# A change to a kernel

A Trainium2 kernel in raw Bass. Each change is traced through the code before it is run; then its result is given, and at the end why.

## The inputs

From the reference program:

~~~python
D_MODEL = 1024
BATCH = 1
SEQ = 512
DEPTH = 1
ATTN_GROUPS = ((128, 1), (512, 4), (2048, 16))
ATTN_HEADS_PER_GROUP = 8
ATTN_HEAD_DIM = 64
ATTN_BLOCK = 128
N_ATTN_HEADS = len(ATTN_GROUPS) * ATTN_HEADS_PER_GROUP
ATTN_QKV_WIDTH = 3 * N_ATTN_HEADS * ATTN_HEAD_DIM
ATTN_OUT = ATTN_HEADS_PER_GROUP * ATTN_HEAD_DIM
GLA_HEADS = 4
GLA_DK = D_MODEL // 2
GLA_DV = D_MODEL
GLA_HK = GLA_DK // GLA_HEADS
GLA_HV = GLA_DV // GLA_HEADS
GLA_GATE_RANK = 16
GLA_TAU = 16.0
GLA_CHUNK = 64
D_FF = 4 * D_MODEL
N_BRANCHES = 2
EPS = 1e-6
_IN_SIZES = (ATTN_QKV_WIDTH, GLA_DK, GLA_DK, GLA_DV, GLA_DV, GLA_GATE_RANK, N_BRANCHES * D_MODEL)
D_IN = sum(_IN_SIZES)
_IN_OFFSETS = tuple(int(v) for v in np.cumsum(_IN_SIZES)[:-1])
DEPTH_2 = 2
HEAD_DIM = 64
A_Q_HEADS = 8
A_KV_HEADS = 2
A_GROUP = A_Q_HEADS // A_KV_HEADS
A_WINDOW = 128
A_BLOCK = 128
B_HEADS = 8
GRID_W = 64
NA_KH = 8
NA_KW = 16
RET_HEADS = 8
RET_DK = D_MODEL // RET_HEADS
RET_DV = 2 * D_MODEL // RET_HEADS
def setup_inputs(seed=0):
    out = dict(first_inputs(seed))
    for name, value in second_inputs(seed + 1).items():
        if name != "x":
            out[name + "_2"] = value
    return out
def setup_inputs(seed=0):
    import zlib
    import numpy as np
    out = dict(_drawn_inputs(seed))
    spreads = {}
    factors = {'norm1_g': 2.944,
     'attn_q_norm_g': 8.0,
     'attn_k_norm_g': 8.0,
     'gla_gate_bias': 3.038,
     'gla_out_norm_g': 6.776,
     'branch_gate_bias': 3.499,
     'norm2_g': 2.709,
     'attn_norm_e_2': 8.0,
     'q_norm_a_2': 8.0,
     'k_norm_a_2': 8.0,
     'sink_a_2': 4.782,
     'q_norm_b_2': 8.0,
     'k_norm_b_2': 8.0,
     'rpb_b_2': 38.458,
     'ret_norm_o_2': 4.055,
     'ret_gn_o_2': 27.605,
     'mlp_norm_2': 2.72}
    for name, (base, spread) in spreads.items():
        noise = np.random.default_rng([zlib.crc32(name.encode()), seed]).standard_normal(out[name].shape)
        drawn = base * np.exp(spread * noise) if base else spread * noise
        out[name] = __import__('jax').numpy.asarray(drawn.astype(out[name].dtype))
    for name, factor in factors.items():
        out[name] = (out[name] * factor).astype(out[name].dtype)
    return out
~~~

## The kernel

This version passes the check below. Parts that the changes do not touch are left out, as marked.

~~~python
from contextlib import ExitStack
import concourse.bass as bass
from concourse import mybir
F32 = mybir.dt.float32
F32R = mybir.dt.float32r
ALU = mybir.AluOpType
ACT = mybir.ActivationFunctionType
AX = mybir.AxisListType
P = 128
SEQ = 512
D = 1024
KD = D // P
NT = SEQ // P
# ... lines 14 to 17 left out
NEG = -1.0e30
E = 64
# ... lines 20 to 38 left out
    def up(self):
        self.n += 1
        return self.n + self.loop
# ... lines 42 to 46 left out
        prev = None
        for spec, part in todo:
# ... lines 49 to 87 left out
    gla = [[[("gla", h, i), ("gla", h, i + 1)] for i in range(0, 12, 2)] for h in range(4)]
# ... lines 89 to 138 left out
def build(nc, a, out, units, steps):
    with ExitStack() as ctx:
# ... lines 141 to 154 left out
        ident = sb("ident", [P, P])
        ones = sb("ones", [P, P])
# ... lines 157 to 161 left out
        arena = sb("arena", [P, 17000])
        squares = stage[:, 0, :]
        psum = ctx.enter_context(nc.psum_tensor("psum", [P, 8, 512], F32))
        MB = psum[:, 7, :]
# ... lines 166 to 174 left out
        dve_step, act_step = sem("dve_step"), sem("act_step")
# ... lines 176 to 180 left out
        NORMS = [("l1", "norm1_g", 0), ("ff0", "norm2_g", 0), ("l2", "attn_norm_e_2", 0), ("ff1", "mlp_norm_2", 0),
# ... lines 182 to 188 left out
        HALVINGS = (64, 32, 16, 8, 4, 2, 1)
        ARENA = 17000
        UNIT_OF = {s[:4]: u for u, s in enumerate(units)}
        XB = psum[:, 6, :]
        at = [0]
        def place(*shape):
            n = 1
            for d in shape:
                n *= d
            v = arena[:, at[0]:at[0] + n]
            at[0] += n
            assert at[0] <= ARENA, at[0]
            if len(shape) == 2:
                v = v.rearrange("p (a b) -> p a b", a=shape[0])
            return v
        r_q, r_k = [place(SEQ) for _ in range(2)], [place(SEQ) for _ in range(2)]
        r_v = [place(NT, 2 * P) for _ in range(2)]
        r_g = [place(2, SEQ) for _ in range(2)]
        r_dist, r_exp = place(7 * P), place(7 * P)
        r_decay = [place(7 * P) for _ in range(2)]
        r_a = place(NT, SEQ)
        r_y, r_sq = place(2, SEQ), place(2, SEQ)
        r_rstd = place(SEQ)
        r_lg, r_lt = place(16), place(16)
        r_sums, r_mean = place(2, NT), place(NT)
# ... lines 214 to 220 left out
        for _ in range(2):
            d_q.append(place(GROUPS, SEQ))
            d_k.append(place(GROUPS, SEQ))
            d_v.append(place(NT, GROUPS * P))
        d_bias = place(512)
        d_p = [place(512) for _ in range(2)]
        d_pt = [place(512) for _ in range(2)]
        d_heads = place(NT, 8 * E)
        d_pick = place(P)
        at[0] = 0
        mixed = place(KD, SEQ)
        def gla_head_places():
            return place(SEQ), place(SEQ), place(NT, 2 * P), place(2, SEQ)
        gate1_at = at[0]
        g_head = [gla_head_places()]
# ... lines 236 to 246 stand in the diff
        tri = sb("tri", [P, P])
        g_mask = sb("g_mask", [P, 6, 32])
        pick_ready, mask_sums, mask_copied, mask_ready = (sem("pick_ready"), sem("mask_sums"), sem("mask_copied"),
                                                          sem("mask_ready"))
        up_in, pa_ones, lg_pe, lg_ln, lg_done = sem("up_in"), sem("pa_ones"), sem("lg_pe"), sem("lg_ln"), sem("lg_done")
        gl_b_pe, gl_b, gl_d, gl_e, gl_f = sem("gl_b_pe"), sem("gl_b"), sem("gl_d"), sem("gl_e"), sem("gl_f")
        gl_level, gl_a, gl_kt_pe, gl_kt = sem("gl_level"), sem("gl_a"), sem("gl_kt_pe"), sem("gl_kt")
        gl_upd, gl_state, gl_pv, gl_o = sem("gl_upd"), sem("gl_state"), sem("gl_pv"), sem("gl_o")
        gl_sq, gl_sum, gl_rstd, gl_out = sem("gl_sq"), sem("gl_sum"), sem("gl_rstd"), sem("gl_out")
        at[0] = 0
        e_q, e_k, e_k2, e_v = place(4, SEQ), place(SEQ), place(SEQ), place(NT, P)
        near_bias = place(8, 256)
        near_first, near_last = place(8, 192), place(8, 192)
        n_q, n_k = [place(SEQ) for _ in range(2)], [place(SEQ) for _ in range(2)]
        n_v = [place(NT, P) for _ in range(2)]
        win_dist, win_bias = place(3 * P), [place(3 * P) for _ in range(2)]
        heads = place(NT, 8 * E)
        e_p = [place(3 * P) for _ in range(3)]
        e_pt = [place(3 * P) for _ in range(2)]
        sinks, sinks_neg = place(8), place(8)
# ... lines 267 to 277 left out
        for h in range(HEADS):
            r = slice(64 * (h % 2), 64 * (h % 2) + 64)
            buf = (h // 2) % 2
            for n in range(NT):
                lo = max(n - 1, 0)
                w0, w1 = (n + 1 - lo) * P, 32 * (n + 1)
                items.append(dict(run="dil", h=h, n=n, lo=lo, w0=w0, w1=w1, width=w0 + 2 * w1, scale=E ** -0.5, sink=None,
                                  bank=2 + len(items) % 3, q=d_q[buf][r].rearrange("p g (j l) -> p g j l", j=4),
# ... lines 286 to 289 left out
        for h in range(HEADS):
            r = slice(64 * (h % 2), 64 * (h % 2) + 64)
            keys = e_k if h // 4 == h % 2 else e_k2
            for n in range(NT):
                lo, hi = max(n - 1, 0), min(n + 2, NT)
# ... lines 295 to 301 left out
        for h in range(HEADS):
            r = slice(64 * (h % 2), 64 * (h % 2) + 64)
            p = h // 2
            for n in range(NT):
                lo, hi = max(P * n - 64, 0), min(P * n + 192, SEQ)
# ... lines 307 to 309 left out
                items.append(dict(
                    run="near", h=h, width=hi - lo, scale=E ** -0.5,
                    segments=[(0, len(items) % 3, n_q[p % 2][r, P * n:P * n + P], n_k[p % 2][r, lo:hi], bias[:, h, :])],
                    blocks=[(rows[i], v[rows[i], (n + i) % NT, :]) for i in range(2)], sink=None, at=64 if n == 0 else 0,
# ... lines 314 to 318 left out
        GL = 8
# ... lines 320 to 333 left out
        def _(sp):
            def load(u, more=0, block=None):
# ... lines 336 to 339 left out
                src = a["packed"][u] if block is None else a["packed"][bass.ds(block, 1)].rearrange("a p c -> (a p) c")
# ... lines 341 to 364 left out
        def _(pool):
# ... lines 366 to 446 left out
        def _(act):
# ... lines 448 to 454 left out
            def continue_with(u, more=0):
# ... lines 456 to 459 left out
                if kind == "head":
                    nc.scalar.activation(t, s, ACT.Square).then_inc(head_sq, 1)
                    act.wait_ge(head_sum, HEADU[u] + 1)
                    nc.scalar.activation(t, XB, ACT.Ln, bias=eps, scale=1.0 / 64).then_inc(act_step, 1)
                    act.wait_ge(act_step, chain.up())
                    nc.scalar.activation(t, t, ACT.Exp, scale=-0.5).then_inc(head_rstd, 1)
                if kind in GATES:
                    if kind == "silu":
                        nc.scalar.activation(t, s, ACT.Abs).then_inc(gate_abs, 1)
                    else:
# ... lines 470 to 472 left out
                        nc.scalar.activation(s, s, ACT.Relu, scale=-1.0, bias=b).then_inc(gate_abs, 1)
                    act.wait_ge(gate_abs, GATEU[u] + 1)
                    nc.scalar.activation(t, t, ACT.Exp, scale=-1.0).then_inc(act_step, 1)
                    act.wait_ge(act_step, chain.up())
                    nc.scalar.activation(t, t, ACT.Ln, bias=1.0).then_inc(gate_ln, 1)
                if kind == "up":
                    nc.scalar.activation(t, s, ACT.Square).then_inc(act_step, 1)
                    act.wait_ge(act_step, chain.up())
                    nc.scalar.copy(first_operand[0][:, which, :], t).then_inc(up_hi, 1)
            def gate(u):
                t = tmp[:, u % 2, :]
                act.wait_ge(gate_log, GATEU[u] + 1)
                nc.scalar.activation(t, t, ACT.Exp, scale=1.0 if units[u][0] == "silu" else -1.0).then_inc(gate_exp, 1)
            def decay(h):
                act.wait_ge(ret_exp, h + 1)
                nc.scalar.activation(r_decay[h % 2], r_exp, ACT.Exp).then_inc(ret_decay, 1)
            def ret(h, part):
                if part == 3:
# ... lines 491 to 493 left out
                    for i in range(2):
                        nc.scalar.activation(r_sq[:, i, :], psum[:, 4 + i, :], ACT.Square).then_inc(ret_sq, 1)
                    if h + 1 < HEADS:
                        decay(h + 1)
                if part == 4:
                    act.wait_ge(ret_var, h + 1)
                    nc.scalar.activation(r_rstd, MB, ACT.Ln, bias=const[:, 1:2], scale=1.0 / (2 * P)).then_inc(act_step, 1)
                    act.wait_ge(act_step, chain.up())
                    nc.scalar.activation(r_rstd, r_rstd, ACT.Exp, scale=-0.5).then_inc(ret_rstd, 1)
            def rates():
# ... lines 504 to 507 left out
                nc.scalar.activation(r_lt, r_lg, ACT.Abs).then_inc(act_step, 1)
                act.wait_ge(act_step, chain.up())
                nc.scalar.activation(r_lt, r_lt, ACT.Exp, scale=-1.0).then_inc(act_step, 1)
                act.wait_ge(act_step, chain.up())
                nc.scalar.activation(r_lt, r_lt, ACT.Ln, bias=1.0).then_inc(rate_ready, 1)
                decay(0)
            def att(run, s, k=0):
# ... lines 515 to 518 left out
                if 0 <= i < count:
# ... lines 520 to 529 left out
                    else:
                        w = SEQ if run == "dil" else 256 if run == "near" else P * len(it["values"])
                        nc.scalar.copy(pt[:, 0:w], psum[:, 5, 0:w]).then_inc(att_copy, 1)
                if s < count:
                    g = at + s
                    it = items[g]
                    at_ = it.get("at", 0)
                    p = it["p"][g % len(it["p"])][:, at_:at_ + it["width"]]
# ... lines 538 to 541 left out
                    if it["sink"] is not None:
                        h = it["sink"]
                        nc.scalar.activation(c[:, 2:3], sinks[:, h:h + 1], ACT.Exp, bias=c[:, 0:1])
                    nc.scalar.activation(p, p, ACT.Exp, bias=c[:, 0:1], accum_out=c[:, 1:2]).then_inc(att_exp, 1)
# ... lines 546 to 548 left out
            def heads_out(half, i):
# ... lines 550 to 552 left out
                hi = (second_operand if half < 0 else first_operand)[0]
                o, src = hi[:, n, :], psum[:, 2 + n % 2, :]
                if half > 0:
                    o, src = o.rearrange("p (r c) -> p c r", r=8), src.rearrange("p (c r) -> p c r", r=8)
                if half < 0:
                    o, src = o.rearrange("p (n i j) -> p n j i", n=NT, j=4), src.rearrange("p (n j i) -> p n j i", n=NT, j=4)
                nc.scalar.copy(o, src).then_inc(out_hi, 1)
                if half < 0 and i == 3:
                    act.wait_ge(out_lo, 3)
# ... lines 562 to 568 stand in the diff
                nc.scalar.activation(l, psum[:, 2 + t, :], ACT.Abs).then_inc(act_step, 1)
                act.wait_ge(act_step, chain.up())
                nc.scalar.activation(l, l, ACT.Exp, scale=-1.0).then_inc(act_step, 1)
                act.wait_ge(act_step, chain.up())
                nc.scalar.activation(l, l, ACT.Ln, bias=1.0).then_inc(lg_ln, 1)
            def gla(h, part):
                if part == 0:
                    act.wait_ge(gl_b_pe, h + 1)
# ... lines 577 to 594 stand in the diff
                if part == 10:
                    act.wait_ge(gl_pv, h + 1)
                    for i in range(2):
                        nc.scalar.copy(g_head[h % 2][i], psum[:, 4 + i, :]).then_inc(gl_o, 1)
# ... lines 599 to 605 stand in the diff
                    nc.scalar.activation(g_b, g_b, ACT.Exp, scale=-0.5).then_inc(gl_rstd, 1)
            def bias():
                act.wait_ge(dist_pool, 1)
                nc.scalar.activation(win_dist, win_dist, ACT.Abs).then_inc(dist_abs, 1)
            def nothing(*_):
                pass
            PARTS = {"ret": ret, "att": att, "heads_out": heads_out, "bias": bias, "lg": lg, "gla": gla, "mask": nothing}
            def static(name):
# ... lines 614 to 619 left out
                    act.dma_start(sinks, a["sink_a_2"].partition_broadcast(P)).then_inc(sink_in, 16)
                    act.dma_start(near_bias, a["near_bias"].rearrange("p (h k) -> p h k", h=HEADS)).then_inc(rpb_in, 16)
                last = first(NORMS[ORDER[name] + 1][0]) - KD
                for u, prev, parts in steps[name]:
                    if u is not None:
                        split_hi(u + 2)
                    if u == steps[name][0][0]:
# ... lines 627 to 637 stand in the diff
                        gate(prev)
            def normed_hi(n, k):
                if n:
                    act.wait_ge(posted, first(NORMS[n][0]) - KD + k + 1)
                else:
                    act.wait_ge(x_in[k], 16)
                _, name, k0 = NORMS[n]
                nc.scalar.activation(normed(n)[0][:, k, :], x[:, k, :], ACT.Copy,
                                     scale=gain(name, k0 + k)).then_inc(norm_hi, 1)
            def square(n, k):
                if k >= 2:
                    act.wait_ge(norm_sum, KD * n + k - 1)
                nc.scalar.activation(tmp[:, k % 2, :], x[:, k, :], ACT.Square).then_inc(norm_sq, 1)
# ... lines 651 to 658 left out
            def norm(n):
                act.wait_ge(norm_total, n + 1)
                nc.scalar.activation(rstd, MB, ACT.Ln, bias=eps, scale=1.0 / D).then_inc(act_step, 1)
                act.wait_ge(act_step, chain.up())
                nc.scalar.activation(rstd, rstd, ACT.Exp, scale=-0.5).then_inc(norm_rstd, 1)
            def ff_block(b, f, n, following=None):
                for j in range(17):
                    if j < 16 and not (following == len(NORMS) and j >= 14):
                        split_hi_ff(b, j + 2, f * 16)
                    if j == 0 and n is not None:
# ... lines 669 to 671 left out
                    if following is not None:
# ... lines 673 to 704 left out
        def _(dve):
            chain = Count()
            def split_lo(u, more=0, kt=KD):
                dve.wait_ge(hi_done, u + 1 + more)
                dve.tensor_tensor(wlo[:, u % 4, 0:kt, :], raw[:, u % 4, 0:kt, :], whi[:, u % 4, 0:kt, :].bitcast(F32),
                                  ALU.subtract).then_inc(lo_done, 1)
            def gate_logarithm(u):
                s, t = stage[:, u % 2, :], tmp[:, u % 2, :]
                dve.wait_ge(gate_ln, GATEU[u] + 1)
                if units[u][0] == "silu":
                    dve.scalar_tensor_tensor(out=t, in0=s, scalar=0.0, in1=t, op0=ALU.min,
                                             op1=ALU.subtract).then_inc(gate_log, 1)
                else:
                    dve.tensor_tensor(t, s, t, ALU.add).then_inc(gate_log, 1)
            def evacuate(u, f=0):
# ... lines 720 to 724 left out
                if kind == "up":
                    dve.scalar_tensor_tensor(out=s, in0=g, scalar=0.0, in1=rstd, op0=ALU.max,
                                             op1=ALU.mult).then_inc(evacuated, 1)
                else:
# ... lines 729 to 735 left out
                    dve.tensor_tensor(s, g, r, ALU.mult).then_inc(evacuated, 1)
            def post(u, f=0):
                kind, _, _, _, _, j = units[u]
# ... lines 739 to 741 left out
                if kind == "copy":
                    which, h = j
                    scale = float(P) ** -0.5 if which in ("k", "gq") else 1.0
# ... lines 745 to 752 left out
                    dve.scalar_tensor_tensor(out=o, in0=g[rows_, :], scalar=scale, in1=rstd[rows_, :], op0=ALU.mult,
                                             op1=ALU.mult).then_inc(posted, 1)
# ... lines 755 to 805 left out
                if kind == "head":
# ... lines 807 to 824 left out
                    if layer == "a" and which == "k":
# ... lines 826 to 829 left out
                        ins = dve.tensor_copy(e_k2[64:128, :], e_k[0:64, :])
# ... lines 831 to 838 left out
                if kind == "up":
                    hi, lo = first_operand
# ... lines 841 to 849 left out
            def rates():
                dve.wait_ge(rate_ready, 1)
                dve.scalar_tensor_tensor(out=r_lg, in0=r_lg, scalar=0.0, in1=r_lt, op0=ALU.min,
                                         op1=ALU.subtract).then_inc(dve_step, 1)
                dve.wait_ge(dve_step, chain.up())
                dve.tensor_scalar(r_lt, r_lg, -1.0, None, ALU.mult).then_inc(dve_step, 1)
                dve.wait_ge(dve_step, chain.up())
                decay(0)
            def ret(h, part):
                if part < 2:
                    for j in (2 * part, 2 * part + 1):
# ... lines 861 to 863 left out
                        dve.tensor_tensor(r_a[:, j, :], psum[:, 2 + j % 2, :],
                                          r_decay[h % 2][:, (3 - j) * P:(3 - j) * P + SEQ], ALU.mult).then_inc(ret_a, 1)
                if part == 3:
                    dve.wait_ge(ret_sq, 2 * h + 2)
                    dve.tensor_tensor(r_sq[:, 0, :], r_sq[:, 0, :], r_sq[:, 1, :], ALU.add).then_inc(ret_total, 1)
                if part == 4:
# ... lines 870 to 873 left out
                    for i in range(2):
                        y = r_y[:, i, :]
                        j = 2 * (h % 4) + i
                        dve.scalar_tensor_tensor(out=y, in0=psum[:, 4 + i, :], scalar=gain("ret_gn_o_2", 2 * h + i), in1=r_rstd,
                                                 op0=ALU.mult, op1=ALU.mult).then_inc(ret_read, 1)
                        dve.wait_ge(ret_read, 2 * h + i + 1)
                        dve.tensor_tensor(y, y, r_g[h % 2][:, i, :], ALU.mult).then_inc(dve_step, 1)
# ... lines 881 to 883 left out
                        dve.tensor_tensor(hlo[:, j, :], y, hhi[:, j, :].bitcast(F32), ALU.subtract).then_inc(ret_out, 1)
                if part == 2 and h + 1 < HEADS:
                    decay(h + 1)
            def att(run, s, k=0):
# ... lines 888 to 891 left out
                def softmax():
# ... lines 893 to 896 left out
                    if run == "win" and s % NT == 0:
# ... lines 898 to 900 left out
                        dve.tensor_scalar(win_bias[h % 2], win_dist, -2.0 ** -(h + 1), None, ALU.mult).then_inc(dve_step, 1)
# ... lines 902 to 909 left out
                    if run == "dil":
                        w0, w1, b = it["w0"], it["w1"], it["bank"]
                        dve.scalar_tensor_tensor(out=p[:, 0:w0], in0=psum[:, b, 0:w0], scalar=it["scale"],
                                                 in1=d_bias[:, 256 - w0:256], op0=ALU.mult, op1=ALU.add)
                        o, src = [v.rearrange("p (g l) -> p g l", g=2) for v in
                                  (p[:, w0:w0 + 2 * w1], psum[:, b, w0:w0 + 2 * w1])]
                        later = d_bias[:, 256:512].rearrange("p (g l) -> p g l", g=2)[:, :, P - w1:P]
                        ins = dve.scalar_tensor_tensor(out=o, in0=src, scalar=it["scale"], in1=later,
# ... lines 918 to 920 left out
                    for c0, b, q, k, bias in it["segments"] if run != "dil" else []:
                        w = k.shape[1]
                        ins = dve.scalar_tensor_tensor(out=p[:, c0:c0 + w], in0=psum[:, 2 + b, 0:w], scalar=it["scale"],
                                                       in1=bias, op0=ALU.mult, op1=ALU.add)
                    ins.then_inc(att_sm, 1)
# ... lines 926 to 928 left out
                    if it["sink"] is None:
# ... lines 930 to 935 left out
                def normalise():
# ... lines 937 to 941 left out
                    if it["sink"] is not None:
                        dve.tensor_tensor(c[:, 2:3], den, c[:, 2:3], ALU.add).then_inc(dve_step, 1)
# ... lines 944 to 948 left out
                    dve.tensor_scalar(it["out"], MB[:, 0:E], c[:, 3:4], None, ALU.mult).then_inc(att_o, 1)
# ... lines 950 to 955 left out
            def heads_out(half, i):
                n = max(4 * half, 0) + i
                dve.wait_ge(out_hi, out_index(half, i) + 1)
                hi, lo = second_operand if half < 0 else first_operand
                o, src, top = lo[:, n, :], psum[:, 2 + n % 2, :], hi[:, n, :].bitcast(F32)
                if half > 0:
                    o, top = [v.rearrange("p (r c) -> p c r", r=8) for v in (o, top)]
                    src = src.rearrange("p (c r) -> p c r", r=8)
                if half < 0:
                    o, top = [v.rearrange("p (n i j) -> p n j i", n=NT, j=4) for v in (o, top)]
                    src = src.rearrange("p (n j i) -> p n j i", n=NT, j=4)
                dve.tensor_tensor(o, src, top, ALU.subtract).then_inc(out_lo, 1)
            def mask():
                dve.wait_ge(mask_sums, 1)
                dve.memset(d_bias[:, 0:384], 0.0)
                ins = dve.tensor_scalar(d_bias[:, 384:512], psum[:, 2, 0:P], -NEG, NEG, ALU.mult, ALU.add)
# ... lines 972 to 1006 stand in the diff
                        dve.wait_ge(gl_pv, h)
                    else:
                        dve.memset(g_a, 0.0).then_inc(dve_step, 1)
                        dve.wait_ge(dve_step, chain.up())
                    dve.tensor_copy(g_a[0:64, :, 64:128], psum[0:64, 3, 0:256].rearrange("p (c t) -> p c t", c=NT))
                    for j in range(2):
                        ins = dve.tensor_copy(g_a[64 * j:64 * j + 32, :, 64 * j + 32:64 * j + 64],
# ... lines 1014 to 1031 stand in the diff
                        if step == 3:
                            dve.tensor_tensor(g_small[:, 0:3, :], g_small[:, 0:3, :], g_small[:, 3:6, :], ALU.add)\
                               .then_inc(dve_step, 1)
                            src = 1
                        else:
                            dve.tensor_tensor(g_small[:, 0, :], g_small[:, 0, :], g_small[:, src, :], ALU.add)\
                               .then_inc(dve_step, 1)
                            src += 1
                        dve.wait_ge(dve_step, chain.up())
                    for j in range(4):
                        s_ = slice(32 * j, 32 * j + 32)
                        ins = dve.tensor_copy(g_a[s_, :, s_], g_small[s_, 0, :].rearrange("p (c t) -> p c t", c=NT))
                    ins.then_inc(gl_a, 1)
# ... lines 1045 to 1057 stand in the diff
                    for i in range(2):
                        y = g_head[h % 2][i]
                        j = 2 * h + i
                        dve.scalar_tensor_tensor(out=y, in0=y, scalar=gain("gla_out_norm_g", i), in1=g_b,
                                                 op0=ALU.mult, op1=ALU.mult).then_inc(dve_step, 1)
                        dve.wait_ge(dve_step, chain.up())
                        dve.tensor_tensor(y, y, r[:, i, :], ALU.mult).then_inc(dve_step, 1)
# ... lines 1065 to 1067 left out
                        dve.tensor_tensor(ulo[:, j, :], y, uhi[:, j, :].bitcast(F32), ALU.subtract).then_inc(gl_out, 1)
            def bias():
                dve.wait_ge(sink_in, 16)
                dve.tensor_scalar(sinks_neg, sinks, -1.0, None, ALU.mult).then_inc(dve_step, 1)
                dve.wait_ge(dve_step, chain.up())
            PARTS = {"ret": ret, "att": att, "heads_out": heads_out, "bias": bias, "lg": lg, "gla": gla, "mask": mask}
            def static(name):
                if name == "l3":
                    rates()
                last = first(NORMS[ORDER[name] + 1][0]) - KD
                for u, prev, parts in steps[name]:
                    if u == steps[name][1][0]:
                        dve.wait_ge(norm_rstd, ORDER[name] + 1)
                    if prev is not None:
# ... lines 1082 to 1095 stand in the diff
                        PARTS[part[0]](*part[1:])
                    if late:
                        post(prev)
            def normed_lo(n, k):
                _, name, k0 = NORMS[n]
                hi, lo = normed(n)
                dve.wait_ge(norm_hi, KD * n + k + 1)
                dve.scalar_tensor_tensor(out=lo[:, k, :], in0=x[:, k, :], scalar=gain(name, k0 + k),
                                         in1=hi[:, k, :].bitcast(F32), op0=ALU.mult,
                                         op1=ALU.subtract).then_inc(norm_lo, 1)
            def add_squares(n, k):
# ... lines 1107 to 1109 left out
                else:
                    dve.wait_ge(norm_sum, KD * n + k)
                    dve.tensor_tensor(squares, squares, tmp[:, k % 2, :], ALU.add).then_inc(norm_sum, 1)
# ... lines 1113 to 1120 left out
            def ff_block(b, f, n, following=None):
                for j in range(17):
                    if j == 1 and n is not None:
# ... lines 1124 to 1128 left out
                    if j:
                        post(b + j - 1, f)
                        if following is not None:
# ... lines 1132 to 1141 left out
            dve.tensor_scalar(nbias[:, :], vec[:, b0:b0 + 16], -1.0, None, ALU.mult).then_inc(vec_ready, 1)
# ... lines 1143 to 1153 left out
        def _(pe):
            mix0, gla_branch0 = UNIT_OF["mix", "w_out", 0, 0], UNIT_OF["branch", "w_gla_branch", 0, 0]
            norm_before = {first(n[0]): i for i, n in enumerate(NORMS)}
            def products(u, n0, n1, hi, lo, more=0):
                kt = units[u][4]
                g = psum[:, u % 2, :]
                for n in range(n0, n1):
# ... lines 1161 to 1166 left out
                    mm = pe.matmul(g, w[:, u % 4, k, :], v[:, k, :], start=n == 0, stop=n == 3 * kt - 1)
                if n1 == 3 * kt:
                    mm.then_inc(unit_done, 1)
# ... lines 1170 to 1176 left out
            def shared_bank(u):
# ... lines 1178 to 1181 left out
                if units[u][0] == "turn":
# ... lines 1183 to 1185 left out
                    for t in range(NT):
                        src = classes[:, t, :] if by_class else stage[:, u % 2, P * t:P * t + P]
                        mm = pe.transpose(XB[:, P * t:P * t + P], src, ident[:, :])
                    mm.then_inc(turned, 1)
# ... lines 1190 to 1192 left out
            def ret(h, part):
# ... lines 1194 to 1201 left out
                if part == 2:
                    if h:
                        pe.wait_ge(ret_read, 2 * h)
                    for j in range(NT):
                        pe.wait_ge(ret_a, NT * h + j + 1)
                        for i in range(2):
                            mm = pe.matmul(psum[:, 4 + i, :], v[:, j, P * i:P * i + P], r_a[:, j, :],
                                           start=j == 0, stop=j == NT - 1)
                    mm.then_inc(ret_pv, 1)
                if part == 4:
                    pe.wait_ge(ret_total, h + 1)
                    pe.matmul(MB, ones[:, :], r_sq[:, 0, :], start=True, stop=True).then_inc(ret_var, 1)
            def att(run, s, k=0):
                at, count = run_at[run], run_n[run]
                turn_lag, use_lag = ATT[run]
                def scores():
# ... lines 1218 to 1228 left out
                    if run == "dil":
# ... lines 1230 to 1233 left out
                        for i in range(2):
                            for j in range(4):
                                mm = pe.matmul(psum[32 * j:32 * j + 32, b, w0 + w1 * i:w0 + w1 * i + w1],
                                               it["q"][:, 1 + i, j, 32 * n:32 * n + 32], it["k"][:, 1 + i, P * j:P * j + w1],
                                               start=True, stop=True)
                    for _, b, q, k, _ in it["segments"] if run != "dil" else []:
                        mm = pe.matmul(psum[:, 2 + b, 0:k.shape[1]], q, k, start=True, stop=True)
                    mm.then_inc(att_qk, 1)
                def use(g):
# ... lines 1243 to 1247 left out
                    if run == "dil":
                        lo, w0, w1, v = it["lo"], it["w0"], it["w1"], it["v"]
                        for b in range(w0 // P):
                            pe.matmul(MB[:, 0:E], pt[:, P * b:P * b + P], v[:, lo + b, 0, :], start=b == 0, stop=False)
                        for i in range(2):
                            for j in range(4):
                                o = 256 + P * i + 32 * j
                                mm = pe.matmul(MB[32 * j:32 * j + 32, 0:E], pt[0:w1, o:o + 32], v[0:w1, j, 1 + i, :],
                                               start=False, stop=i == 1)
                        mm.then_inc(att_pv, 1)
                        return
                    if run == "near":
                        for b, (rows, v) in enumerate(it["blocks"]):
                            mm = pe.matmul(MB[:, 0:E], pt[rows, P * b:P * b + P], v, start=b == 0, stop=b == 1)
                        mm.then_inc(att_pv, 1)
                        return
                    n = len(it["values"])
                    for b in range(n):
                        mm = pe.matmul(MB[:, 0:E], pt[:, P * b:P * b + P], it["values"][b], start=b == 0, stop=b == n - 1)
                    mm.then_inc(att_pv, 1)
                def turn(g):
# ... lines 1269 to 1273 left out
                    if run == "near":
                        pe.transpose(psum[:, 5, 0:P], p[:, 0:P], ident[:, :])
                        n = it["at"] + it["width"] - P
                        mm = pe.transpose(psum[0:n, 5, P:2 * P], p[:, P:P + n], ident[:, :])
                        mm.then_inc(att_t, 1)
                        return
                    n = it["w0"] // P if run == "dil" else len(it["values"])
                    for b in range(n):
                        mm = pe.transpose(psum[:, 5, P * b:P * b + P], p[:, P * b:P * b + P], ident[:, :])
                    if run == "dil":
                        w0, w1 = it["w0"], it["w1"]
                        for i in range(2):
                            mm = pe.transpose(psum[0:w1, 5, 256 + P * i:256 + P * i + P], p[:, w0 + w1 * i:w0 + w1 * i + w1],
                                              ident[:, :])
                    mm.then_inc(att_t, 1)
# ... lines 1289 to 1302 left out
            def heads_out(half, i):
# ... lines 1304 to 1313 left out
                src = d_heads if first_layer else heads
                for t in range(NT):
                    mm = pe.transpose(psum[:, 2 + n % 2, P * t:P * t + P], src[:, t, P * i:P * i + P], ident[:, :])
                mm.then_inc(out_pe, 1)
# ... lines 1318 to 1321 left out
                if t == 0:
                    pe.wait_ge(up_in, 32)
                    pe.wait_ge(posted, UNIT_OF["copy", "w_in", 0, PA] + 1)
                    pe.wait_ge(out_lo, 4)
                pe.matmul(psum[:, 2 + t, :], g_pa[0:17, P * t:P * t + P], g_up[0:17, :], start=True, stop=True).then_inc(lg_pe, 1)
            def gla(h, part):
                q, k, v, r = g_head[h % 2]
# ... lines 1329 to 1335 stand in the diff
                        for c in range(NT):
                            mm = pe.matmul(psum[0:64, 3, 64 * c:64 * c + 64], ke[:, P * c:P * c + 64],
                                           qe[:, P * c + 64:P * c + P], start=True, stop=True)
                    elif n == 1:
                        for c in range(NT):
                            for j in range(2):
                                o = P * c + 64 * j
                                mm = pe.matmul(psum[64 * j:64 * j + 32, 3, 256 + 32 * c:288 + 32 * c], ke[:, o:o + 32],
                                               qe[:, o + 32:o + 64], start=True, stop=True)
                    else:
                        i = n - 2
                        for c in range(NT):
                            for j in range(4):
                                o = P * c + 32 * j
                                at_ = P * (i % 4) + 32 * c
                                mm = pe.matmul(psum[32 * j:32 * j + 32, 4 + i // 4, at_:at_ + 32], ke[:, o:o + 32],
                                               qe[:, o:o + 32], start=True, stop=True)
                    mm.then_inc(gl_level, 1)
                if part == 0:
                    pe.wait_ge(posted, UNIT_OF["turn", "w_in", 0, VG + 2 * P * h + P] + 1)
                    if h == 0:
                        pe.wait_ge(lg_done, NT)
                    else:
                        pe.wait_ge(gl_state, 3 * h)
# ... lines 1360 to 1398 stand in the diff
            PARTS = {"ret": ret, "att": att, "heads_out": heads_out, "bias": nothing, "lg": lg, "gla": gla, "mask": mask,
                     "shared_bank": shared_bank}
            def operands_ready(u):
                names = units[u][:4]
                if names == ("branch", "w_attn_branch", 0, 0):
                    pe.wait_ge(out_lo, 4)
                if names == ("branch", "w_gla_branch", 0, 0):
# ... lines 1406 to 1422 left out
            def static(name):
                for u, prev, parts in steps[name]:
                    if u is not None:
# ... lines 1426 to 1430 left out
                        elif units[u][0] in ("down", "branch"):
                            hi, lo = second_operand if name == "l1" else first_operand
                            operand = hi[:, k0:, :], lo[:, k0:, :]
# ... lines 1434 to 1436 left out
                    soon = any(part[0] == "gla" for part in parts)
                    shared = [("shared_bank", prev)] * (prev in shared_before)
                    between = parts + shared if soon else shared + parts
                    n = len(between) + 1
                    lead = 10 if shared and not soon else 0
                    for i, part in enumerate(between):
                        if u is not None:
# ... lines 1444 to 1449 left out
            def norm(n):
                pe.wait_ge(norm_sum, KD * (n + 1))
                pe.matmul(MB, ones[:, :], squares, start=True, stop=True).then_inc(norm_total, 1)
# ... lines 1453 to 1481 left out
    for u, (_, name, row, col, kt, _) in enumerate(units):
# ... lines 1483 to 1506 left out
~~~

## The check

Each version is built for the chip and then run in the instruction-level simulator with its race detector on. The run must end, and the outputs must be finite and agree with the reference within bounds. A version can fail by a data race, a semaphore race, a deadlock, NaN or inf, wrong values, a read of memory that it has not written, or a refusal by the build. The simulator fills memory that was never written with NaN and refuses most reads of bytes that still belong to an earlier tile.

## Change 1, to the kernel above

~~~diff
--- before.py
+++ after.py
@@ -236,11 +236,13 @@
         g_lg = place(NT, 4 * P)
         g_head.append(gla_head_places())
         g_b = place(SEQ)
-        g_e, g_qe = [place(SEQ) for _ in range(2)], [place(SEQ) for _ in range(2)]
+        g_z = [place(SEQ) for _ in range(3)]
+        g_qb, g_kb, g_sq = place(SEQ), g_z[1], [g_z[2], g_z[0]]
         g_a = place(NT, P)
         g_small = place(6, P)
         g_state, g_kt = place(2 * P), place(NT, P)
-        g_states = [g_state, g_small[:, 0:2, :].rearrange("p a b -> p (a b)")]
+        g_states = [None, g_state] + [g_small[:, i:i + 2, :].rearrange("p a b -> p (a b)") for i in (0, 2)]
+        updates = [psum[:, 2, 0:256], psum[:, 3, 0:256], MB[:, 0:256]]
         g_last = place(NT)
         gate1 = arena[:, gate1_at:gate1_at + KD * SEQ].rearrange("p (k t) -> p k t", k=KD)
         g_pa, g_up = g_kt.rearrange("p a b -> p (a b)"), g_a.rearrange("p a b -> p (a b)")
@@ -562,7 +564,7 @@
                     act.wait_ge(out_pe, 4)
                     gate_up_load()
             def lg(t):
-                l = g_e[t % 2]
+                l = g_z[t % 2]
                 act.wait_ge(lg_pe, t + 1)
                 if t >= 2:
                     act.wait_ge(lg_done, t - 1)
@@ -577,18 +579,19 @@
                     if h:
                         act.wait_ge(gl_out, 2 * h)
                     nc.scalar.copy(g_b, psum[:, 2, :]).then_inc(gl_b, 1)
-                if part < 7 or part == 8:
-                    n = min(part, 7)
+                def decayed(n):
                     act.wait_ge(gl_d, 8 * h + n + 1)
-                    e = g_e[part % 2]
-                    nc.scalar.activation(e, e, ACT.Abs).then_inc(act_step, 1)
-                    act.wait_ge(act_step, chain.up())
-                    nc.scalar.activation(e, e, ACT.Exp, scale=-1.0 / 16).then_inc(gl_e, 1)
-                if part == 7:
-                    act.wait_ge(gl_level, GL * h + 6)
-                    nc.scalar.activation(g_e[1], g_b, ACT.Exp, scale=1.0 / 16)
+                    z = g_z[n % 3] if n < 7 else g_kb
+                    nc.scalar.activation(z, z, ACT.Exp, scale=1.0 / 16).then_inc(gl_e, 1)
+                if part == 0:
+                    decayed(0)
+                if part <= 5:
+                    decayed(part + 1)
+                if part == 6:
+                    nc.scalar.activation(g_qb, g_b, ACT.Exp, scale=1.0 / 16)
                     nc.scalar.activation(g_last, g_b.rearrange("p (c t) -> p c t", c=NT)[:, :, P - 1], ACT.Exp,
                                          scale=1.0 / 16).then_inc(gl_e, 1)
+                    decayed(7)
                 if part == 9:
                     act.wait_ge(gl_kt_pe, h + 1)
                     nc.scalar.copy(g_kt, psum[:, 3, :]).then_inc(gl_kt, 1)
@@ -599,7 +602,7 @@
                 if part == 11:
                     for i in range(2):
                         act.wait_ge(gl_o, 2 * h + i + 1)
-                        nc.scalar.activation(g_qe[i], g_head[h % 2][i], ACT.Square).then_inc(gl_sq, 1)
+                        nc.scalar.activation(g_sq[i], g_head[h % 2][i], ACT.Square).then_inc(gl_sq, 1)
                     act.wait_ge(gl_sum, h + 1)
                     nc.scalar.activation(g_b, MB, ACT.Ln, bias=eps, scale=1.0 / (2 * P)).then_inc(act_step, 1)
                     act.wait_ge(act_step, chain.up())
@@ -627,11 +630,12 @@
                         norm(ORDER[name])
                     soon = any(part[0] == "gla" for part in parts)
                     if soon:
-                        for part in parts:
-                            gla(*part[1:])
+                        gla(*parts[0][1:])
                     if prev is not None:
                         continue_with(prev)
                         squares_after(ORDER[name] + 1, prev - last)
+                    if soon:
+                        gla(*parts[1][1:])
                     for part in parts if not soon else []:
                         PARTS[part[0]](*part[1:])
                     if prev is not None and units[prev][0] in GATES:
@@ -972,35 +976,49 @@
                 ins.then_inc(mask_copied, 1)
             def lg(t):
                 dve.wait_ge(lg_ln, t + 1)
-                dve.scalar_tensor_tensor(out=g_lg[:, t, :], in0=psum[:, 2 + t, :], scalar=0.0, in1=g_e[t % 2],
+                dve.scalar_tensor_tensor(out=g_lg[:, t, :], in0=psum[:, 2 + t, :], scalar=0.0, in1=g_z[t % 2],
                                          op0=ALU.min, op1=ALU.subtract).then_inc(lg_done, 1)
             def gla(h, part):
                 q, k, v, r = g_head[h % 2]
                 k_n = 9 * h
                 b3 = g_b.rearrange("p (c t) -> p c t", c=NT)
+                def halves(v, n):
+                    m = HALVINGS[n]
+                    v = v.rearrange("p (b t) -> p b t", t=2 * m)
+                    return v[:, :, 0:m], v[:, :, m:2 * m]
                 def difference(n):
-                    m = HALVINGS[n] if n < 7 else P // 2
-                    at_ = m - 1 if n < 7 else P - 1
-                    blocks = g_b.rearrange("p (b t) -> p b t", t=2 * m)
-                    e = g_e[n % 2].rearrange("p (b t) -> p b t", t=2 * m)
-                    if n >= 2:
-                        dve.wait_ge(gl_level, GL * h + n - 1)
-                    elif h:
+                    if n == 7:
+                        dve.wait_ge(gl_level, GL * h + 5)
+                        ref = b3[:, :, P - 1:P].to_broadcast([P, NT, P])
+                        dve.tensor_tensor(g_kb.rearrange("p (c t) -> p c t", c=NT), ref, b3, ALU.subtract).then_inc(gl_d, 1)
+                        return
+                    if n >= 3:
+                        dve.wait_ge(gl_level, GL * h + n - 2)
+                    elif h and n == 0:
                         dve.wait_ge(gl_kt_pe, h)
-                    ref = blocks[:, :, at_:at_ + 1].to_broadcast([P, SEQ // (2 * m), 2 * m])
-                    dve.tensor_tensor(e, blocks, ref, ALU.subtract).then_inc(gl_d, 1)
+                        dve.wait_ge(gl_sum, h)
+                    m = HALVINGS[n]
+                    early, late = halves(g_b, n)
+                    ke, qe = halves(g_z[n % 3], n)
+                    ref = early[:, :, m - 1:m].to_broadcast([P, SEQ // (2 * m), m])
+                    dve.tensor_tensor(ke, ref, early, ALU.subtract)
+                    dve.tensor_tensor(qe, late, ref, ALU.subtract).then_inc(gl_d, 1)
                 def factors(n):
                     dve.wait_ge(gl_e, k_n + n + 1)
-                    e = g_e[n % 2]
-                    dve.tensor_tensor(g_qe[n % 2], q, e, ALU.mult)
-                    dve.tensor_tensor(e, k, e, ALU.mult).then_inc(gl_f, 1)
+                    ke, qe = halves(g_z[n % 3], n)
+                    dve.tensor_tensor(ke, halves(k, n)[0], ke, ALU.mult)
+                    dve.tensor_tensor(qe, halves(q, n)[1], qe, ALU.mult).then_inc(gl_f, 1)
                 if part == 0:
                     dve.wait_ge(gl_b, h + 1)
                     difference(0)
+                    difference(1)
                 if 1 <= part <= 7:
                     factors(part - 1)
                     if part < 7:
-                        difference(part)
+                        difference(part + 1)
+                if part == 7:
+                    dve.wait_ge(gl_e, k_n + 8)
+                    dve.tensor_tensor(g_qb, q, g_qb, ALU.mult).then_inc(gl_f, 1)
                 if part == 5:
                     dve.wait_ge(gl_level, GL * h + 2)
                     if h:
@@ -1014,18 +1032,14 @@
                                               psum[64 * j:64 * j + 32, 3, 256:384].rearrange("p (c t) -> p c t", c=NT))
                     ins.then_inc(gl_a, 1)
                 if part == 8:
-                    dve.wait_ge(gl_level, GL * h + 6)
-                    dve.wait_ge(gl_e, k_n + 8)
-                    dve.tensor_tensor(g_qe[1], q, g_e[1], ALU.mult).then_inc(gl_f, 1)
-                    difference(8)
                     dve.wait_ge(gl_e, k_n + 9)
-                    dve.tensor_tensor(g_e[0], k, g_e[0], ALU.mult).then_inc(gl_f, 1)
+                    dve.tensor_tensor(g_kb, k, g_kb, ALU.mult).then_inc(gl_f, 1)
                 if part == 9:
                     dve.wait_ge(gl_level, GL * h + 8)
-                    for i in range(6):
-                        src = psum[:, 4 + i // 4, P * (i % 4):P * (i % 4) + P].rearrange("p (c t) -> p c t", c=NT)
-                        m = g_mask[:, i:i + 1, :].to_broadcast([P, NT, 32])
-                        ins = dve.tensor_tensor(g_small[:, i, :].rearrange("p (c t) -> p c t", c=NT), src, m, ALU.mult)
+                    for bank, lo, hi in ((4, 0, 4), (5, 4, 6)):
+                        src = psum[:, bank, 0:P * (hi - lo)].rearrange("p (i c t) -> p i c t", c=NT, t=32)
+                        m = g_mask[:, lo:hi, :].rearrange("p i (c t) -> p i c t", c=1).to_broadcast([P, hi - lo, NT, 32])
+                        ins = dve.tensor_tensor(g_small[:, lo:hi, :].rearrange("p i (c t) -> p i c t", c=NT), src, m, ALU.mult)
                     ins.then_inc(dve_step, 1)
                     dve.wait_ge(dve_step, chain.up())
                     for step in (3, 1, 1):
@@ -1045,13 +1059,13 @@
                 if part == 10:
                     for c in range(NT - 1):
                         dve.wait_ge(gl_upd, 3 * h + c + 1)
-                        new, old = g_states[(c + 1) % 2], g_states[c % 2]
+                        new, old = g_states[c + 1], g_states[c]
                         if c == 0:
-                            dve.tensor_copy(new, psum[:, 2, 0:256]).then_inc(gl_state, 1)
+                            dve.tensor_copy(new, updates[c]).then_inc(gl_state, 1)
                         else:
                             dve.wait_ge(gl_state, 3 * h + c)
                             dve.scalar_tensor_tensor(out=new, in0=old, scalar=g_last[:, c:c + 1],
-                                                     in1=psum[:, 2, 0:256], op0=ALU.mult, op1=ALU.add).then_inc(gl_state, 1)
+                                                     in1=updates[c], op0=ALU.mult, op1=ALU.add).then_inc(gl_state, 1)
                 if part == 11:
                     dve.wait_ge(gl_rstd, h + 1)
                     dve.wait_ge(posted, UNIT_OF["silu", "w_in", 0, RG + 2 * P * h + P] + 1)
@@ -1082,14 +1096,15 @@
                         evacuate(prev)
                     soon = any(part[0] == "gla" for part in parts)
                     if soon:
-                        for part in parts:
-                            gla(*part[1:])
+                        gla(*parts[0][1:])
                     if u is not None:
                         split_lo(u + 2, kt=units[u + 2][4])
                     late = prev is not None and units[prev][0] in GATES
                     if late:
                         gate_logarithm(prev)
-                    elif prev is not None:
+                    if soon:
+                        gla(*parts[1][1:])
+                    if prev is not None and not late:
                         post(prev)
                         squares_after(ORDER[name] + 1, prev - last)
                     for part in parts if not soon else []:
@@ -1329,7 +1344,7 @@
                 def level(n):
                     if n < 7:
                         pe.wait_ge(gl_f, 9 * h + n + 1)
-                        ke, qe = g_e[n % 2], g_qe[n % 2]
+                        ke = qe = g_z[n % 3]
                     else:
                         ke, qe = k, q
                     if n == 0:
@@ -1360,39 +1375,41 @@
                     for c in range(NT):
                         mm = pe.matmul(psum[:, 2, P * c:P * c + P], g_lg[:, c, P * h:P * h + P], tri[:, :], start=True, stop=True)
                     mm.then_inc(gl_b_pe, 1)
-                if part == 2:
+                if part == 1:
                     if h:
                         pe.wait_ge(gl_kt, h)
                         pe.wait_ge(gl_o, 2 * h)
-                if 2 <= part <= 8:
-                    level(part - 2)
+                if 1 <= part <= 7:
+                    level(part - 1)
                 if part == 8:
                     level(7)
                 if part == 9:
                     pe.wait_ge(gl_f, 9 * h + 9)
                     pe.wait_ge(gl_a, 2 * h + 1)
                     for c in range(NT):
-                        mm = pe.transpose(psum[:, 3, P * c:P * c + P], g_e[0][:, P * c:P * c + P], ident[:, :])
+                        mm = pe.transpose(psum[:, 3, P * c:P * c + P], g_kb[:, P * c:P * c + P], ident[:, :])
                     mm.then_inc(gl_kt_pe, 1)
                 if part == 10:
                     pe.wait_ge(gl_a, 2 * h + 2)
                     pe.wait_ge(gl_kt, h + 1)
+                    if h:
+                        pe.wait_ge(gl_rstd, h)
+                    for c in range(NT - 1):
+                        pe.matmul(updates[c], g_kt[:, c, :], v[:, c, :], start=True, stop=True).then_inc(gl_upd, 1)
                     for c in range(NT):
-                        if c:
-                            pe.wait_ge(gl_state, 3 * h + c)
-                        if c < NT - 1:
-                            pe.matmul(psum[:, 2, 0:256], g_kt[:, c, :], v[:, c, :], start=True, stop=True).then_inc(gl_upd, 1)
                         for i in range(2):
-                            o = psum[:, 4 + i, P * c:P * c + P]
-                            mm = pe.matmul(o, v[:, c, P * i:P * i + P], g_a[:, c, :], start=True, stop=c == 0)
-                            if c:
-                                mm = pe.matmul(o, g_states[c % 2][:, P * i:P * i + P], g_qe[1][:, P * c:P * c + P],
-                                               start=False, stop=True)
+                            mm = pe.matmul(psum[:, 4 + i, P * c:P * c + P], v[:, c, P * i:P * i + P], g_a[:, c, :],
+                                           start=c == 0, stop=False)
+                    for c in range(1, NT):
+                        pe.wait_ge(gl_state, 3 * h + c)
+                        for i in range(2):
+                            mm = pe.matmul(psum[:, 4 + i, P * c:P * c + P], g_states[c][:, P * i:P * i + P],
+                                           g_qb[:, P * c:P * c + P], start=False, stop=c == NT - 1)
                     mm.then_inc(gl_pv, 1)
                 if part == 11:
                     for i in range(2):
                         pe.wait_ge(gl_sq, 2 * h + i + 1)
-                        mm = pe.matmul(MB, ones[:, :], g_qe[i], start=i == 0, stop=i == 1)
+                        mm = pe.matmul(MB, ones[:, :], g_sq[i], start=i == 0, stop=i == 1)
                     mm.then_inc(gl_sum, 1)
             def nothing(*_):
                 pass
~~~

### Trace

1. The diff in order.
 - Places: `g_e`, `g_qe` (four SEQ tiles) become `g_z[0..2]` and `g_qb`; `g_kb` aliases `g_z[1]`, `g_sq` aliases `g_z[2]`, `g_z[0]`. `g_states` gets three real tiles, two of them in `g_small`. `updates` names banks 2, 3 and 7 (MB).
 - ACT `lg`: scratch becomes `g_z[t % 2]`.
 - ACT `gla`: Abs is dropped, `decayed(n)` is added, part 6 makes `g_qb` and `g_last`; part 11 squares into `g_sq`.
 - ACT and DVE `static`: the two gla parts straddle `continue_with`, or `split_lo` and `gate_logarithm`.
 - DVE: half-block `difference` and `factors`, new waits, a two-instruction mask multiply, a new state chain.
 - PE: levels run one part earlier; part 10 is reordered, with a `gl_rstd` wait and new start flags.

2. Space and `lg`. The four old SEQ tiles become four, so the later arena offsets stay. `lg` uses `g_z[0]`, `g_z[1]`; PE part 0 of head 0 waits `lg_done` at NT, and `gl_b` follows from it, so `difference(0)` and `difference(1)` come after the last scratch use.

3. Counts per head.
 - `gl_d`: DVE part 0 gives n=0,1 and parts 1..6 give n=2..7, eight in all. `decayed(n)` waits `8 * h + n + 1`, which fits.
 - `gl_e`: ACT part 0 gives 1,2; parts 1..5 give 3..7; part 6 gives 8 (`g_last`) and 9 (`decayed(7)`). DVE part 7 waits `k_n + 8`, part 8 waits `k_n + 9`; nine per head agrees with `k_n = 9 * h`.
 - `gl_f`: seven from `factors`, one for `g_qb`, one for `g_kb`, so PE's `9 * h + 9` is right.
 - `gl_level`: PE parts 1..7 give levels 0..6 and part 8 gives level 7, eight in all, which agrees with `GL = 8`.
 - ACT drops one `act_step` increment with each removed `chain.up()`. DVE part 9 still makes one increment on the last multiply.

4. Does the rotation of three tiles overwrite something a level still reads? `difference(n)` for n>=3 waits `GL * h + n - 2`, reached by level n-3, the previous user of slot n%3. n=3: value 1, level 0. n=6: value 4, level 3. n=7 writes `g_z[1]` and waits `GL * h + 5`, level 4, its last user. At the head border, tile 1 is read by the transposes (`gl_kt_pe`), and tiles 2 and 0 by the sum matmuls (`gl_sum`). `difference(0)` of h>0 waits both before writing 0, 1 and later 2. ACT's squares into tiles 2 and 0 follow ACT's `gl_pv` wait, after all levels of the head. No overwrite.

5. Do the waits close a cycle? DVE part p waits for level p-2 (PE part p-1), which waits `factors(p-2)` (DVE part p-1). `factors(p-1)` needs `decayed(p-1)`, ACT part p-2, or ACT part 0 for p=1. ACT part p needs `difference(p+1)` from DVE part p. DVE part 7 needs ACT part 6, which sits before `continue_with` of its step. Every wait points to an earlier or equal part.

6. Does ACT's moved `continue_with(prev)` deadlock? For kind "head" it waits `head_sum`. If `shared_bank(prev)` makes that sum, PE issues it after both gla parts, and PE part 11 waits `gl_sq` from ACT part 11, now behind `continue_with`: a cycle if a head unit were `prev` in the step of parts 10 and 11. The step lists are left out. But `lg` waits `out_lo` 4, the end of the dilated attention, whose q and k come from the first layer's head units; the next layer's heads need the output of this one. So gla steps see no head unit. Gate kinds wait only on ACT's own increments and the evacuation in the printed lines, and DVE's `evacuate(prev)` comes before its gla part. DVE `gate_logarithm` needs `gate_ln`, which ACT gives after its first gla part; DVE has by then issued its first part too. `gate(prev)` on ACT needs `gate_log`, issued before DVE's second part. `parts[1]` exists, since the gla list is built in pairs. `squares_after` concerns the last KD units, after the branch that consumes gla.

7. Values. `difference` now forms ref−early and late−ref. `g_b` is a running sum of log-sigmoids, never increasing beyond rounding, so both are ≤0 and Exp with scale 1/16 equals the old exp(−|·|/16). Level 0 reads columns 0..63 as keys and 64..127 as queries of each 128, exactly the two halves for m=64. Level 1 reads 32 and 32 with m=32. Levels 2..6 multiply a full 32 by 32 block of one tile with itself; only early key by late query is meaningful. The other pairs are finite. The old code formed decays in those pairs that were wrong too, so `g_mask` had to zero them. n=6: m=1, views [P,256,1], with the reference equal to the early column; legal and zero. `g_kb` uses the reference at P-1 minus b, also right. No value changes.

8. Mask multiply. For bank 4 the source is 512 columns as i=4, c=4, t=32, matching `at_ = P * (i % 4) + 32 * c`; for bank 5, 256 columns with i=2. The mask is [P,n,1,32] broadcast to [P,n,4,32], three free dims. Is that too many? The Trainium skill's page on DVE scalar operands gives tensor_tensor three 3-D patterns, and partitions are carried apart from them; `heads_out` already issues three permuted free dims. Only one input is in PSUM. Legal.

9. `g_qb`: ACT writes it in part 6 and the previous head's readers finished before ACT's part 10 `gl_pv` wait. DVE multiplies it after `k_n + 8`; PE reads it after `9 * h + 9`. `g_last` is read by DVE in part 10, before `gl_state` and so before `gl_pv`. Both ordered.

10. PSUM of the updates. Bank 2 held the cumulative sums, copied by ACT before `gl_d`. Bank 3 held levels 0 and 1 (`gl_a` 2h+1) and the transposes (`gl_kt` h+1), both waited on. Bank 7: for h>0, ACT's Ln of the previous head is behind the `gl_rstd` wait at h. For h=0 the earlier MB readers are the attention's normalise and the norm, closed by `out_lo` 4 in `lg` and `norm_rstd`. PE issues part 11's MB sum after waiting `gl_state` 3h+3, DVE's last read of MB. The next head's level 0 into bank 3 follows `gl_state` 3h in part 0. DVE reads bank 2 while PE writes 3, 7, 4 and 5: different banks.

11. State chain. c=0 writes `g_state`; c=1 writes `g_small[0:2]` from it after `gl_state` 3h+1; c=2 writes `g_small[2:4]` after 3h+2. Part 9's reads of `g_small` precede `gl_a` 2h+2, which PE awaits before `gl_upd`. The next head's part 9 writes `g_small` after `gl_level`, later on PE than the state reads. PE reads `g_states[c]` after 3h+c. The c=0 branch never touches `None`.

12. Accumulation in banks 4 and 5. c=0 starts with True and clears the bank's bits. Chunks 1..3 write with start False onto clear bits, so they overwrite, as the Trainium skill's PSUM page says. The second loop adds to c=1..3 with no further start in between, so no partial sum is lost. Chunks 0..2 never see stop=True; the same page says last_mm has no observable effect. How the simulator treats that flag is not shown.

13. Weighing. No fault was found. The riskiest access is update 2 in MB, closed by `pe.wait_ge(gl_rstd, h)` and the `gl_state` 3h+3 wait; next is the single start per bank, closed by the bit rule. The remaining doubt is the unseen step lists and the stop flag. The forecast is a pass.

Verdict before the run: it passes the check (chance of passing: 84 in 100).

### Result

The version passed the check. It also gave the right result on a Trainium2 chip.

## Why change 1 passed

A near version failed with a data race:

~~~text
RaceCondition: Single-core race (core 0)
WRITE(arena) without proper synchronization with prior op READ(arena) which is PE instruction #2502, but this WRITE is only synchronized with PE instructions through #2493.
Prior Instruction I-12111 :  PE Matmult wait:S[gl_state]>=1 out=[dt.float32@psum_set+2176:[[4096, 128], [1, 128]]] in=[dt.float32@arena_set+14464:[[17000, 128], [1, 128]], dt.float32@arena_set+15360:[[17000, 128], [1, 128]]] start_tensor_calc=False stop_tensor_calc=False tile_size=(128, 128) tile_position=(0, 0) 
[cut]
~~~

From that version to this one:

~~~diff
--- before.py
+++ after.py
@@ -242,6 +242,6 @@
         g_small = place(6, P)
         g_state, g_kt = place(2 * P), place(NT, P)
+        g_states = [None, g_state] + [g_small[:, i:i + 2, :].rearrange("p a b -> p (a b)") for i in (0, 2)]
         updates = [psum[:, 2, 0:256], psum[:, 3, 0:256], MB[:, 0:256]]
-        g_states = [g_state, g_small[:, 0:2, :].rearrange("p a b -> p (a b)")]
         g_last = place(NT)
         gate1 = arena[:, gate1_at:gate1_at + KD * SEQ].rearrange("p (k t) -> p k t", k=KD)
@@ -1060,5 +1060,5 @@
                     for c in range(NT - 1):
                         dve.wait_ge(gl_upd, 3 * h + c + 1)
-                        new, old = g_states[(c + 1) % 2], g_states[c % 2]
+                        new, old = g_states[c + 1], g_states[c]
                         if c == 0:
                             dve.tensor_copy(new, updates[c]).then_inc(gl_state, 1)
@@ -1404,5 +1404,5 @@
                         pe.wait_ge(gl_state, 3 * h + c)
                         for i in range(2):
-                            mm = pe.matmul(psum[:, 4 + i, P * c:P * c + P], g_states[c % 2][:, P * i:P * i + P],
+                            mm = pe.matmul(psum[:, 4 + i, P * c:P * c + P], g_states[c][:, P * i:P * i + P],
                                            g_qb[:, P * c:P * c + P], start=False, stop=c == NT - 1)
                     mm.then_inc(gl_pv, 1)
~~~

The easiest place to break was the state chain in part 10. The change issues all three updates before any state matmul, so `gl_upd` no longer orders a DVE state write after PE's read of an earlier state. `g_states = [None, g_state] + [...]` gives each chunk its own tile, so no state is overwritten within a head.

The near version alternated two tiles. Chunk 0 wrote `g_small[:, 0:2, :]`, chunk 1 `g_state`, and chunk 2 `g_small[:, 0:2, :]` again, after waiting only on `gl_upd` 3h+3 and `gl_state` 3h+2.

The message names PE's read waiting `gl_state` >= 1. Its output, 2176, is bank 4 plus 128. Its inputs are 15360, the start of `g_small`, and 14464, which is `g_qb` plus 128. That is chunk 1, i=0. Synchronisation through #2493 fits the third update; eight `g_a` matmuls then lead to #2502. The write's own line is cut, so it is likely DVE's chunk 2 write.

In the kernel before the change, the update for chunk 2 stood behind chunk 1's state matmuls on PE, so `gl_upd` covered that read. The rule, from the message: a write needs an ordering with the earlier read.

The trace in hindsight. The forecast was right. Step 11 decided it: it lists `g_state`, `g_small[0:2]`, `g_small[2:4]` as separate destinations. It never asked whether a later state write could meet PE's read of an earlier one, and step 13 ranked MB as riskiest instead.

Step 7, "legal and zero", is false for half of n=6: `ke` is ref minus early, zero, but `qe` is late minus ref, generally nonzero. Step 8, "gives tensor_tensor three 3-D patterns", overreads: the page says only that `s3s3d3_tt` has three 3-D patterns and no immediates.

Step 6 rested on left-out step lists and `shared_bank` lines, step 10 on left-out attention lines for h=0. The pass settles, for this run, the deadlock doubt, the mask multiply's build and the simulator's handling of the stop flag; the chip's result was also right.

To carry over. When updates are hoisted ahead of the matmuls that read the states, recheck each reused state tile: the update's semaphore no longer shows that the earlier state has been read, so either each state has its own tile or the write waits on its reader.
